# A change to a kernel

A Trainium2 kernel in Tile for eight cores. Each change is traced through the code before it is run; then its result is given, and at the end why.

## The inputs

From the reference program:

~~~python
D_MODEL = 1024
BATCH = 1
SEQ = 512
DEPTH = 2
GRID_W = 64
CTX_LEN = 256
N_MIXERS = 3
Q_BLOCK = 128
ROPE_BASE = 10000.0
NORM_EPS = 1e-6
DIFF_DH = 64
DIFF_HEADS = D_MODEL // (2 * DIFF_DH)
GQA_DH = 128
GQA_HEADS = D_MODEL // GQA_DH
GQA_KV_HEADS = max(GQA_HEADS // 4, 1)
GQA_GROUP = GQA_HEADS // GQA_KV_HEADS
GLA_HEADS = 4
GLA_DK = D_MODEL // 2
GLA_DV = D_MODEL
GLA_DK_H = GLA_DK // GLA_HEADS
GLA_DV_H = GLA_DV // GLA_HEADS
GLA_GATE_RANK = 16
GLA_TAU = 16.0
GLA_CHUNK = 64
FFN_HIDDEN = ((8 * D_MODEL // 3 + 255) // 256) * 256
N_A = len(range(0, DEPTH, N_MIXERS))
N_B = len(range(1, DEPTH, N_MIXERS))
N_C = len(range(2, DEPTH, N_MIXERS))
kernel_name = 'hybrid_diff_gqa_gla_prefix_dit'
~~~

The reference program's inputs, by name, type and shape, before any split over the cores:

~~~text
x: bfloat16 [1, 512, 1024]
c: bfloat16 [1, 1024]
ctx: bfloat16 [1, 256, 1024]
c_ctx: bfloat16 [1024]
ada_w: bfloat16 [2, 1024, 6144]
ada_b: bfloat16 [2, 6144]
norm1_g: bfloat16 [2, 1024]
norm2_g: bfloat16 [2, 1024]
ffn_w_gu: bfloat16 [2, 1024, 5632]
ffn_w_down: bfloat16 [2, 2816, 1024]
diff_w_in: bfloat16 [1, 1024, 3072]
diff_w_out: bfloat16 [1, 1024, 1024]
diff_q_norm: bfloat16 [1, 64]
diff_k_norm: bfloat16 [1, 64]
diff_lambda_q1: bfloat16 [1, 64]
diff_lambda_k1: bfloat16 [1, 64]
diff_lambda_q2: bfloat16 [1, 64]
diff_lambda_k2: bfloat16 [1, 64]
diff_subln: bfloat16 [1, 128]
gqa_w_in: bfloat16 [1, 1024, 1536]
gqa_w_out: bfloat16 [1, 1024, 1024]
gqa_q_norm: bfloat16 [1, 128]
gqa_k_norm: bfloat16 [1, 128]
gla_w_in: bfloat16 [0, 1024, 3072]
gla_gate_w1_fwd: bfloat16 [0, 1024, 16]
gla_gate_w2_fwd: bfloat16 [0, 16, 512]
gla_gate_b_fwd: bfloat16 [0, 512]
gla_gate_w1_bwd: bfloat16 [0, 1024, 16]
gla_gate_w2_bwd: bfloat16 [0, 16, 512]
gla_gate_b_bwd: bfloat16 [0, 512]
gla_out_norm: bfloat16 [0, 256]
gla_w_out: bfloat16 [0, 1024, 1024]
~~~

## The kernel

This version passes the check below. Parts that the changes do not touch are left out, as marked.

~~~python
import math
import numpy as np
import concourse.bass as bass
from concourse import mybir
from concourse.kernels.custom_comms.mesh import tile_mesh_einops_device
BF = mybir.dt.bfloat16
FH = mybir.dt.float16
F32 = mybir.dt.float32
FR = mybir.dt.float32r
ACTF = mybir.ActivationFunctionType
OP = mybir.AluOpType
AX = mybir.AxisListType
# ... lines 13 to 15 left out
LAMBDA_INIT = 0.2
NM = 32
N = 256
HID = 352
KT = [(0, 128), (128, 128), (256, 96)]
def input_shard_spec():
    return {
        "x": (None, ALL, None),
        "ctx": (None, ALL, None),
        "c": (None, ALL),
        "c_ctx": (ALL,),
        "ada_w": (None, ALL, None),
        "ffn_w_down": (None, ALL, None),
    }
def rope_tables(dh):
    q = dh // 4
    half = dh // 2
    inv = (10000.0 ** (-np.arange(0, half, 2, dtype=np.float32) / np.float32(half))).astype(np.float32)
    tok = np.arange(512)
    tok = tok.reshape(8, 2, 32).transpose(1, 0, 2).reshape(-1)
    cos = np.zeros((128, 512), np.float32)
    sin = np.zeros((128, 512), np.float32)
    for p in range(128):
        d = p % dh
        pos = (tok // 64 if d < half else tok % 64).astype(np.float32)
        ang = pos * inv[(d % half) % q]
        cos[p] = np.cos(ang)
        sign = -1.0 if (d % half) < q else 1.0
        sin[p] = sign * np.sin(ang)
    return cos, sin
def kernel(tc, ins, outs):
    nc = tc.nc
    out = outs[0][0] if len(outs[0].shape) == 3 else outs[0]
    cos0, sin0 = rope_tables(64)
    cos1, sin1 = rope_tables(128)
    tabs = {n: nc.inline_tensor(a, name=n) for n, a in dict(cos0=cos0, sin0=sin0, cos1=cos1, sin1=sin1).items()}
    eye = np.eye(128, dtype=np.float32)
    blk = np.zeros((128, 128), np.float32)
    blk[:64, :64] = 1
    blk[64:, 64:] = 1
    perm = np.zeros((128, 128), np.float32)
    for m in range(128):
        perm[m + 32 if (m % 64) < 32 else m - 32, m] = 1.0
    c16 = nc.inline_tensor(np.concatenate([eye, blk, perm, np.ones((128, 128), np.float32)], 1).astype(np.float16), name="c16")
    cf32 = nc.inline_tensor(np.concatenate([eye, perm], 1), name="cf32")
    def collective(dst, src, pattern, stream, a2a=False):
        kw = {"rearrange" if a2a else "repeat": pattern}
        tile_mesh_einops_device(tc, dst, src, replica_groups=GROUPS, stream=stream, **kw)
    pid = nc.sync.partition_id()
    with tc.sbuf_pool(name="w", bufs=1) as wp, tc.sbuf_pool(name="act", bufs=1) as ap, \
            tc.sbuf_pool(name="tmp", bufs=2) as tp, tc.psum_pool(name="ps", bufs=1) as pp, \
            tc.manual_schedule(engines={mybir.EngineType.PE, mybir.EngineType.Activation, mybir.EngineType.DVE,
                                        mybir.EngineType.Pool, mybir.EngineType.SP}):
        mark = {"pe": None}
        def mm(*a, **k):
            mark["pe"] = nc.tensor.matmul(*a, **k)
        def bank(shape, dt=F32):
            return pp.tile(shape, dt, name="b", tag="b", bufs=4)
        def load(dst, src, gate=True):
            d = nc.sync.dma_start(out=dst, in_=src)
            if gate and mark["pe"] is not None:
                tc.add_manual_dep(d.ins, mark["pe"].ins.name,
                                  mybir.DependencyInfo(mybir.DependencyClass.Sync, mybir.DependencyReason.DATA), reason="prefetch")
        cvec = ap.tile([128, 2], BF, name="cvec")
        with nc.allow_non_contiguous_dma(reason="two short vectors"):
            nc.sync.dma_start(out=cvec[:, 0:1], in_=ins["c"][:, :].rearrange("o p -> p o"))
            nc.scalar.dma_start(out=cvec[:, 1:2], in_=ins["c_ctx"][:].rearrange("(p o) -> p o", o=1))
        adaA = wp.tile([128, 2048], BF, name="adaA")
        adaB = wp.tile([128, 4096], BF, name="adaB", tag="wd1")
        adaC = wp.tile([128, 6144], BF, name="adaC", tag="gu1")
        nc.sync.dma_start(out=adaA[:], in_=ins["ada_w"][0, :, 0:2048])
        xin = ap.tile([96, 1024], BF, name="xin", tag="mine")
        nc.sync.dma_start(out=xin[0:32, :], in_=ins["ctx"][0])
        nc.sync.dma_start(out=xin[32:96, :], in_=ins["x"][0])
        cst = wp.tile([128, 512], FH, name="cst")
        nc.scalar.dma_start(out=cst[:], in_=c16[:, :])
        ident, blk16, perm16, one16 = (cst[:, i * 128:(i + 1) * 128] for i in range(4))
        vec = wp.tile([128, 128], BF, name="vec")
        nc.vector.memset(vec[:], 0.0)
        vecb = wp.tile([128, 128], BF, name="vecb")
# ... lines 96 to 101 stand in the diff
                return adaC[:, c * 128:(c + 1) * 128]
            return adaA[:, c * 128:(c + 1) * 128] if c < 16 else adaB[:, c * 128 - 2048:c * 128 - 1920]
        w0 = wp.tile([128, 8, 3, 128], BF, name="w0", tag="w0")
        def load_w0(j):
# ... lines 106 to 111 stand in the diff
        nc.vector.reciprocal(ce[:], ce[:])
        cs = ap.tile([128, 2], F32, name="cs")
        nc.vector.tensor_tensor(out=cs[:], in0=ce[:], in1=cvec[:], op=OP.mult)
        ch = ap.tile([128, 4], FH, name="ch")
        nc.vector.tensor_copy(ch[:, 0:2], cs[:])
        nc.vector.tensor_tensor(out=ch[:, 2:4], in0=cs[:], in1=ch[:, 0:2], op=OP.subtract)
        modT = wp.tile([128, 2, 48, 2], F32, name="modT")
        vT = wp.tile([128, 128], F32, name="vT")
        bT = wp.tile([128, 96], F32, name="bT")
        def mod_send(name, pieces):
            n = sum(c1 - c0 for _, c0, c1 in pieces)
            ps = bank([128, 96, 4])
            mine = ap.tile([128, n, 2], F32, name=f"mm{name}")
            every = ap.tile([128, 8, n, 2], F32, name=f"me{name}", tag="ys", bufs=2)
            i = 0
            for l, c0, c1 in pieces:
                for c in range(c0, c1):
                    mm(ps[:, i, :], lhsT=ada(l, c), rhs=ch[:], start=True, stop=True)
                    i += 1
            lo = ap.tile([128, n, 2], F32, name=f"ml{name}")
            nc.vector.tensor_copy(lo[:], ps[:, 0:n, 2:4])
            nc.vector.tensor_tensor(out=mine[:], in0=ps[:, 0:n, 0:2], in1=lo[:], op=OP.add)
            collective(every[:].rearrange("p r a b -> p r (a b)"), mine[:].rearrange("p a b -> p (a b)"), "R p f -> S p R f", "mod")
            return every
        def mod_recv_pool(pieces, every):
            for k in (4, 2, 1):
                nc.gpsimd.tensor_tensor(out=every[:, 0:k], in0=every[:, 0:k], in1=every[:, k:2 * k], op=OP.add)
            i = 0
            for l, c0, c1 in pieces:
                m = c1 - c0
                nc.gpsimd.tensor_tensor(out=modT[:, l, c0:c1, :], in0=every[:, 0, i:i + m, :],
                                        in1=bT[:, l * 48 + c0:l * 48 + c1].unsqueeze(2).to_broadcast([128, m, 2]), op=OP.add)
                i += m
        def mod_recv(name, pieces, every):
            i = 0
            for l, c0, c1 in pieces:
                m = c1 - c0
                red = ap.tile([128, m, 2], F32, name=f"mr{name}{l}")
                nc.vector.reduce_sum(red[:], every[:, :, i:i + m, :].rearrange("p r a b -> p a b r"), axis=AX.X)
                nc.vector.tensor_tensor(out=modT[:, l, c0:c1, :], in0=red[:],
                                        in1=bT[:, l * 48 + c0:l * 48 + c1].unsqueeze(2).to_broadcast([128, m, 2]), op=OP.add)
                i += m
# ... lines 154 to 159 stand in the diff
        pa = [(0, 0, 16)]
# ... lines 161 to 172 stand in the diff
            load(tab[n][:], tabs[n][:, :])
        lamv = ap.tile([128, 4, 64], BF, name="lamv")
        for j, n in enumerate(["diff_lambda_q1", "diff_lambda_k1", "diff_lambda_q2", "diff_lambda_k2"]):
            load(lamv[:, j, :], ins[n][:, :].to_broadcast([128, 64]))
        cf = wp.tile([128, 256], F32, name="cf")
        load(cf[:], cf32[:, :])
        identb = wp.tile([128, 128], BF, name="identb")
        nc.vector.tensor_copy(identb[:], ident)
        oneb = wp.tile([128, 128], BF, name="oneb")
        nc.vector.memset(oneb[:], 1.0)
        epsc = wp.tile([128, 1], F32, name="epsc")
        nc.vector.memset(epsc[:], EPS)
        xT = [ap.tile([128, 8, NM], F32, name=f"xT{c}") for c in range(3)]
        psx = bank([128, 8, 96], BF)
        for t in range(8):
            nc.tensor.transpose(psx[:, t, :], xin[:, t * 128:(t + 1) * 128], identb[0:96, 0:96])
        for c in range(3):
            (nc.vector.tensor_copy if c else nc.scalar.copy)(xT[c][:], psx[:, :, c * NM:(c + 1) * NM])
        sqs, hs, halls = {}, {}, {}
        def square(c):
            sqs[c] = tp.tile([128, 8, NM], BF, name="sq", tag="sq", bufs=3)
            nc.scalar.activation(sqs[c][:], xT[c][:], ACTF.Square)
        def norm_stats(c):
            ps = bank([128, NM])
            for t in range(8):
                mm(ps[:], lhsT=oneb[:], rhs=sqs[c][:, t, :], start=t == 0, stop=t == 7)
            rs = tp.tile([128, NM], F32, name="rs", tag="rs", bufs=3)
            nc.scalar.activation(rs[:], ps[:], ACTF.Ln, scale=1.0 / 1024, bias=epsc[:])
            nc.scalar.activation(rs[:], rs[:], ACTF.Exp, scale=-0.5)
            return rs
        def norm_gain(c, G):
            k = 1 if c == 0 else 0
            xn = tp.tile([128, 8, NM], F32, name="xn", tag="xn", bufs=3)
            nc.vector.tensor_tensor(out=xn[:], in0=xT[c][:], in1=G[:, :, k:k + 1].to_broadcast([128, 8, NM]), op=OP.mult)
# ... lines 207 to 213 stand in the diff
            collective(hall[:], h[:], "R p t f -> S p t R f", c)
            halls[c] = hall[:].rearrange("p t r f -> p t (r f)")
# ... lines 216 to 221 stand in the diff
        psv = bank([128, 128], BF)
        nc.tensor.transpose(psv[0:128, 0:32], vec[0:32, :], identb[0:32, 0:32])
        nc.vector.tensor_copy(vT[:, 0:32], psv[:, 0:32])
        vecp = wp.tile([128, 128], BF, name="vecp")
        for h in range(2):
            nc.gpsimd.tensor_copy(vecp[32:64, :].rearrange("p (a b f) -> p a b f", b=2, f=16)[:, :, h, :],
                                  vec[32:64, :].rearrange("p (a b f) -> p a b f", b=2, f=16)[:, :, 1 - h, :])
        psg = bank([128, 2, 32], BF)
        nc.tensor.transpose(psg[:, 0, :], vec[32:64, :], identb[32:64, 32:64])
        nc.tensor.transpose(psg[:, 1, :], vecp[32:64, :], identb[32:64, 32:64])
        gq = wp.tile([128, 4], F32, name="gq")
        gr = wp.tile([128, 4], F32, name="gr")
        nc.scalar.activation(gq[:, 0:1], psg[:, 0, 0:1], ACTF.Copy, scale=0.125)
        nc.scalar.copy(gq[:, 1:2], psg[:, 0, 1:2])
        nc.scalar.activation(gr[:, 0:1], psg[:, 1, 0:1], ACTF.Copy, scale=0.125)
        nc.scalar.copy(gr[:, 1:2], psg[:, 1, 1:2])
        nc.scalar.activation(gq[:, 2:3], psg[:, 0, 3:4], ACTF.Copy, scale=128 ** -0.5)
        nc.scalar.copy(gq[:, 3:4], psg[:, 0, 4:5])
        sg0 = wp.tile([128, 1], F32, name="sg0")
        nc.scalar.activation(sg0[:], psg[:, 0, 2:3], ACTF.Copy, scale=1.0 - LAMBDA_INIT)
        ropes = {}
        def build_rope(l):
            cg = wp.tile([128, 2, 2, N], F32, name=f"rcos{l}", tag="rcos")
            sg = wp.tile([128, 2, 2, N], F32, name=f"rsin{l}", tag="rsin")
            for dst, n, g in ((cg, "cos", gq), (sg, "sin", gr)):
                for j in range(2):
                    src = tab[f"{n}{l}"][:].rearrange("p (a f) -> p a f", a=2)
                    sc = g[:, 2 * l + j:2 * l + j + 1]
                    if l:
                        nc.gpsimd.tensor_scalar_mul(dst[:, :, j, :], src, sc)
                    else:
                        nc.scalar.activation(dst[:, :, j, :], src, ACTF.Copy, scale=sc)
            ropes[l] = (cg, sg)
# ... lines 255 to 261 stand in the diff
        ls = ap.tile([128, 2], F32, name="ls")
        nc.vector.reduce_sum(ls[:], lp[:], axis=AX.X)
        le = ap.tile([128, 2], F32, name="le")
        nc.scalar.activation(le[:], ls[:], ACTF.Exp)
        nlam = ap.tile([128, 1], F32, name="nlam")
        nc.vector.tensor_tensor(out=nlam[:], in0=le[:, 1:2], in1=le[:, 0:1], op=OP.subtract)
        nc.vector.tensor_scalar_add(nlam[:], nlam[:], -LAMBDA_INIT)
        build_rope(0)
        wo, gu, wd = {}, {}, {}
# ... lines 271 to 351 stand in the diff
            res, ns, L = st["S", l, c, i]
            n = len(res)
            rl = tp.tile([128, 2], F32, name="rl", tag="rl", bufs=4)
            nc.vector.reciprocal(rl[:, 0:n], L[:, 0:n])
            Ds = []
            for s in range(n):
                D = tp.tile([128, 128], FH, name="D", tag="D", bufs=6)
                if s == 0:
                    nc.vector.tensor_scalar_mul(D[:], ident, rl[:, 0:1])
                else:
                    nc.vector.tensor_scalar(out=D[:], in0=ident, scalar1=rl[:, 1:2], scalar2=nlam[:], op0=OP.mult, op1=OP.mult)
                Ds.append(D)
            st["D", l, c, i] = Ds
        def T(l, c, i):
            res, ns, L = st.pop(("S", l, c, i))
            Ds = st.pop(("D", l, c, i))
            nk = ns // 128
            aT = tp.tile([128, 6, 128], FH, name="aT", tag="aT", bufs=2)
            for k0 in range(0, nk, 3):
                k1 = min(k0 + 3, nk)
                pst = bank([128, 3, 128])
                for j in range(k0, k1):
                    for s in range(len(res)):
                        mm(pst[:, j - k0, :], lhsT=res[s][:, j * 128:(j + 1) * 128], rhs=Ds[s][:], start=s == 0, stop=s == len(res) - 1)
                (nc.vector.tensor_copy if k0 == 0 else nc.scalar.copy)(aT[:, k0:k1, :], pst[:, 0:k1 - k0, :])
            st["T", l, c, i] = aT, nk
        def PV(l, c, i):
            aT, nk = st.pop(("T", l, c, i))
            if i == 0:
                st["O", c] = bank([128, N])
            psO = st["O", c]
            for j in range(nk):
                mm(psO[:, i * 128:(i + 1) * 128], lhsT=v16[l][:, j, :], rhs=aT[:, j, :], start=j == 0, stop=j == nk - 1)
        def osq(l, c):
            sq = tp.tile([128, N], BF, name="osq", tag="osq")
            nc.scalar.activation(sq[:], st["O", c][:], ACTF.Square, scale=128 ** -0.5)
            st["osq", c] = sq
        def osend(l, c):
            psO = st.pop(("O", c))
            o = ap.tile([128, N], FH, name=f"o{c}", tag=f"o{c}")
            if l == 0:
                pst = bank([128, N])
                mm(pst[:], lhsT=oneb[:], rhs=st["osq", c][:], start=True, stop=True)
                rs = tp.tile([128, N], F32, name="ors", tag="ors")
                nc.scalar.activation(rs[:], pst[:], ACTF.Ln, bias=epsc[:])
                nc.scalar.activation(rs[:], rs[:], ACTF.Exp, scale=-0.5)
                nc.vector.scalar_tensor_tensor(out=o[:], in0=psO[:], scalar=sg0[:], in1=rs[:], op0=OP.mult, op1=OP.mult)
            else:
                nc.vector.tensor_copy(o[:], psO[:])
# ... lines 401 to 411 stand in the diff
            for t in range(8):
                for hd in range(8):
                    mm(ps[:, t, :], lhsT=wo[l][:, hd, t * 128:(t + 1) * 128], rhs=g[:, hd, :], start=hd == 0, stop=hd == 7)
            residual(c, ps, l, 2)
            square(c)
        def n2(l, c):
            norm_send(c, l, norm_stats(c), norm_gain(c, G2[l]), 3)
        def n1(c):
            norm_send(c, 1, norm_stats(c), norm_gain(c, G1[1]), 0)
        def up(l, c, kt):
            if kt == 0:
                st["a", c] = ap.tile([128, 3, N], FH, name=f"a{c}", tag=f"a{c}")
            a = st["a", c]
            c0, cn = KT[kt]
            ps = bank([128, 2, N])
            for g in range(2):
                for t in range(8):
                    mm(ps[0:cn, g, :], lhsT=gu[l][:, t, g, c0:c0 + cn], rhs=halls[c][:, t, :], start=t == 0, stop=t == 7)
            sg = tp.tile([128, N], F32, name="sg", tag="sg")
            nc.scalar.activation(sg[0:cn], ps[0:cn, 0, :], ACTF.Exp, scale=-1.0)
            nc.vector.tensor_scalar(out=sg[0:cn], in0=sg[0:cn], scalar1=1e18, scalar2=1.0, op0=OP.min, op1=OP.add)
            nc.scalar.activation(sg[0:cn], sg[0:cn], ACTF.Ln)
# ... lines 434 to 603 stand in the diff
        up(1, 2, 2)
# ... lines 605 to 621 stand in the diff
~~~

## The check

Each version is built for the chip and then run in the instruction-level simulator with its race detector on. The run must end, and the outputs must be finite and agree with the reference within bounds. A version can fail by a data race, a semaphore race, a deadlock, NaN or inf, wrong values, a read of memory that it has not written, or a refusal by the build. The simulator fills memory that was never written with NaN and refuses most reads of bytes that still belong to an earlier tile. Tile gives a tile its slot at its first write; tiles of one tag take their slots in the order in which the code first writes them, while other ready work may be reordered; a deadlock over slots is found when the kernel is built. The race detector takes semaphore waits and drains, with what follows from them, as order. Queue order serves between TensorE's matmuls and transposes, except in the row-tile case below; on another engine it does not order a compute instruction's write after an earlier compute instruction's read, whatever the distance. It also counts as data races, when nothing orders them, two engines on one PSUM bank and 32-partition quadrant, reads included; two matmuls from different row tiles of one tiling mode into one bank and quadrant; and two Pool instructions in which different Q7 cores both read or both write the same 16 partitions, the cores being counted from each operand's start partition. A wait on an engine's compute instruction covers its earlier compute instructions. Most reads of SBUF or PSUM bytes last written under another tensor's name are refused, padding included.

## Change 1, to the kernel above

~~~diff
--- before.py
+++ after.py
@@ -96,6 +96,7 @@
         nc.vector.memset(vecb[:], 0.0)
         nc.scalar.dma_start(out=vecb[0:96, :], in_=ins["ada_b"][:, :].rearrange("l (c f) -> (l c) f", f=128))
         nc.scalar.dma_start(out=vec[0:16, :], in_=ins["norm1_g"][:, :].rearrange("l (c f) -> (l c) f", f=128))
+        nc.scalar.dma_start(out=vec[16:32, :], in_=ins["norm2_g"][:, :].rearrange("l (c f) -> (l c) f", f=128))
         nc.scalar.preload_act_table_set("natural_log_exp_and_others")
         def ada(l, c):
             if l:
@@ -106,6 +107,11 @@
             load(w0[:, :, j, :], ins["diff_w_in"][0, :, bass.ds(pid * 128 + 1024 * j, 128)].rearrange("(k p) c -> p k c", p=128))
         load_w0(0)
         load_w0(1)
+        for j, n in enumerate(["diff_q_norm", "diff_k_norm"]):
+            for s in range(2):
+                nc.sync.dma_start(out=vec[32 + j:33 + j, 64 * s:64 * s + 64], in_=ins[n][:, :])
+        for j, n in enumerate(["diff_subln", "gqa_q_norm", "gqa_k_norm"]):
+            nc.sync.dma_start(out=vec[34 + j:35 + j, :], in_=ins[n][:, :])
         ce = ap.tile([128, 2], F32, name="ce")
         nc.scalar.activation(ce[:], cvec[:], ACTF.Exp, scale=-1.0)
         nc.vector.tensor_scalar_add(ce[:], ce[:], 1.0)
@@ -154,6 +160,10 @@
         G1 = [wp.tile([128, 8, 2], F32, name=f"G1{l}") for l in range(2)]
         G2 = [wp.tile([128, 8, 2], F32, name=f"G2{l}") for l in range(2)]
         def gain(dst, l, seg, row, e=nc.vector):
+            if e is nc.vector:
+                e.scalar_tensor_tensor(out=dst[:], in0=modT[:, l, seg * 8:seg * 8 + 8, :], scalar=1.0,
+                                       in1=vT[:, row:row + 8].unsqueeze(2).to_broadcast([128, 8, 2]), op0=OP.add, op1=OP.mult)
+                return
             e.tensor_scalar_add(dst[:], modT[:, l, seg * 8:seg * 8 + 8, :], 1.0)
             e.tensor_tensor(out=dst[:], in0=dst[:],
                                     in1=vT[:, row:row + 8].unsqueeze(2).to_broadcast([128, 8, 2]), op=OP.mult)
@@ -161,12 +171,6 @@
         pb = [(0, 16, 48), (1, 0, 48)]
         ea = mod_send("a", pa)
         load_w0(2)
-        nc.sync.dma_start(out=vec[16:32, :], in_=ins["norm2_g"][:, :].rearrange("l (c f) -> (l c) f", f=128))
-        for j, n in enumerate(["diff_q_norm", "diff_k_norm"]):
-            for s in range(2):
-                nc.sync.dma_start(out=vec[32 + j:33 + j, 64 * s:64 * s + 64], in_=ins[n][:, :])
-        for j, n in enumerate(["diff_subln", "gqa_q_norm", "gqa_k_norm"]):
-            nc.sync.dma_start(out=vec[34 + j:35 + j, :], in_=ins[n][:, :])
         tab = {}
         for n in ("cos0", "sin0"):
             tab[n] = tp.tile([128, 512], F32, name=n, tag="qn" if n == "cos0" else "rot")
@@ -207,7 +211,8 @@
             return xn
         def norm_send(c, l, rs, xn, seg):
             k = 1 if c == 0 else 0
-            nc.vector.tensor_tensor(out=xn[:], in0=xn[:], in1=rs[:].unsqueeze(1).to_broadcast([128, 8, NM]), op=OP.mult)
+            by = rs[:, :, k:k + 1] if len(rs.shape) == 3 else rs[:].unsqueeze(1)
+            nc.vector.tensor_tensor(out=xn[:], in0=xn[:], in1=by.to_broadcast([128, 8, NM]), op=OP.mult)
             h = ap.tile([128, 8, NM], FH, name=f"h{c}", tag=f"h{c}", bufs=2)
             nc.vector.tensor_tensor(out=h[:], in0=xn[:], in1=modT[:, l, seg * 8:seg * 8 + 8, k:k + 1].to_broadcast([128, 8, NM]), op=OP.add)
             hall = ap.tile([128, 8, 8, NM], FH, name=f"hall{c}", tag=f"hall{c}", bufs=2)
@@ -216,6 +221,11 @@
         for c in range(3):
             square(c)
         rss = [norm_stats(c) for c in range(3)]
+        xrs = []
+        for c in range(3):
+            xr = tp.tile([128, 8, NM], F32, name="xr", tag="xn", bufs=3)
+            nc.vector.tensor_tensor(out=xr[:], in0=xT[c][:], in1=rss[c][:].unsqueeze(1).to_broadcast([128, 8, NM]), op=OP.mult)
+            xrs.append(xr)
         psv = bank([128, 128], BF)
         nc.tensor.transpose(psv[:], vecb[:], identb[:])
         nc.vector.tensor_copy(bT[:], psv[:, 0:96])
@@ -255,7 +265,7 @@
         mod_recv("a", pa, ea)
         gain(G1[0], 0, 1, 0)
         for c in range(3):
-            norm_send(c, 0, rss[c], norm_gain(c, G1[0]), 0)
+            norm_send(c, 0, G1[0], xrs[c], 0)
         lp = ap.tile([128, 2, 64], F32, name="lp")
         lamv4 = lamv[:].rearrange("p (a b) f -> p a b f", b=2)
         nc.vector.tensor_tensor(out=lp[:], in0=lamv4[:, :, 0, :], in1=lamv4[:, :, 1, :], op=OP.mult)
@@ -271,81 +281,91 @@
         qk16 = {l: ap.tile([128, 3, 2, N], FH if l else FR, name=f"qk{l}") for l in range(2)}
         v16 = {l: ap.tile([128, 6, 128], FH, name=f"v{l}") for l in range(2)}
         st = {}
-        def qk_mm(l, c, W):
-            ps = bank([128, 2, N])
-            j0 = 1 if (l == 1 and c == 0) else 0
-            for j in range(j0, 2):
+        def qk_mm(l, c, W, js=(0, 1)):
+            if ("ps", c) not in st:
+                st["ps", c] = bank([128, 2, N])
+            ps = st["ps", c]
+            a, b = js[0], js[-1] + 1
+            for j in js:
                 for t in range(8):
                     mm(ps[:, j, :], lhsT=W[:, t, j, :], rhs=halls[c][:, t, :], start=t == 0, stop=t == 7)
+            qh = None
+            if c and l:
+                qh = tp.tile([128, 2, N], FH, name="qh", tag="qh")
+                nc.scalar.copy(qh[:, a:b], ps[:, a:b])
             sq = tp.tile([128, 2, N], FH, name="qsq", tag="qsq")
-            nc.scalar.activation(sq[:, j0:, :], ps[:, j0:, :], ACTF.Square, scale=0.125 if l == 0 else 128 ** -0.5)
-            rot = qn = None
-            if c:
-                cg, sg = ropes[l]
-                qn = tp.tile([128, 2, N], F32, name="qn", tag="qn")
-                rot = tp.tile([128, 2, N], F32, name="rot", tag="rot")
-                if l == 0:
-                    nc.vector.stream_shuffle(rot[:], ps[:], [(i + 16) % 32 for i in range(32)])
-                    nc.vector.tensor_tensor(out=qn[:], in0=ps[:], in1=cg[:, c - 1], op=OP.mult)
-                    nc.vector.tensor_tensor(out=rot[:], in0=rot[:], in1=sg[:, c - 1], op=OP.mult)
-                    nc.vector.tensor_tensor(out=qn[:], in0=qn[:], in1=rot[:], op=OP.add)
-                else:
-                    qh = tp.tile([128, 2, N], FH, name="qh", tag="qsq")
-                    nc.scalar.copy(qh[:], ps[:])
-                    nc.vector.tensor_tensor(out=qn[:], in0=ps[:], in1=cg[:, c - 1], op=OP.mult)
-                    rot = (rot, qh)
-            st["qk", c] = (ps, sq, j0, rot, qn)
+            nc.scalar.activation(sq[:, a:b], ps[:, a:b], ACTF.Square, scale=0.125 if l == 0 else 128 ** -0.5)
+            st["qk", c, js] = (sq, qh)
+        def qk_rope(l, c, js=(0, 1)):
+            ps = st["ps", c]
+            a, b = js[0], js[-1] + 1
+            cg, sg = ropes[l]
+            qn = tp.tile([128, 2, N], F32, name="qn", tag="qn")
+            rot = tp.tile([128, 2, N], F32, name="rot", tag="rot")
+            src = ps
+            if l:
+                src = bank([128, 2, N])
+                mm(src[:, a:b], lhsT=perm16, rhs=st["qk", c, js][1][:, a:b], start=True, stop=True)
+            else:
+                nc.vector.stream_shuffle(rot[:, a:b], ps[:, a:b], [(i + 16) % 32 for i in range(32)])
+                src = rot
+            nc.vector.tensor_tensor(out=qn[:, a:b], in0=ps[:, a:b], in1=cg[:, c - 1, a:b], op=OP.mult)
+            nc.vector.tensor_tensor(out=rot[:, a:b], in0=src[:, a:b], in1=sg[:, c - 1, a:b], op=OP.mult)
+            nc.vector.tensor_tensor(out=qn[:, a:b], in0=qn[:, a:b], in1=rot[:, a:b], op=OP.add)
+            st["rope", c, js] = qn
         def v_mm(l, c, W):
             ps = bank([128, 2, 128])
             for i in range(2):
                 for t in range(8):
                     mm(ps[:, i, :], lhsT=halls[c][:, t, i * 128:(i + 1) * 128], rhs=W[:, t, 2, :], start=t == 0, stop=t == 7)
             nc.scalar.copy(v16[l][:, 2 * c:2 * c + 2, :], ps[:])
-        def qk_post(l, c):
-            ps, sq, j0, rot, qn = st.pop(("qk", c))
+        def qk_stat(l, c, js=(0, 1)):
+            sq, _ = st["qk", c, js]
+            a, b = js[0], js[-1] + 1
             pst = bank([128, 2, N])
-            mm(pst[:, j0:, :], lhsT=blk16 if l == 0 else one16, rhs=sq[:, j0:, :], start=True, stop=True)
+            mm(pst[:, a:b], lhsT=blk16 if l == 0 else one16, rhs=sq[:, a:b], start=True, stop=True)
             rs = tp.tile([128, 2, N], F32, name="qrs", tag="qrs")
-            nc.scalar.activation(rs[:, j0:, :], pst[:, j0:, :], ACTF.Ln, bias=epsc[:])
-            nc.scalar.activation(rs[:, j0:, :], rs[:, j0:, :], ACTF.Exp, scale=-0.5)
+            nc.scalar.activation(rs[:, a:b], pst[:, a:b], ACTF.Ln, bias=epsc[:])
+            nc.scalar.activation(rs[:, a:b], rs[:, a:b], ACTF.Exp, scale=-0.5)
+            st["rs", c, js] = rs
+        def qk_fin(l, c, js=(0, 1)):
+            rs = st["rs", c, js]
+            a, b = js[0], js[-1] + 1
             q16 = qk16[l][:, c, :, :]
-            if l == 1 and c:
-                rot, qh = rot
-                psr = bank([128, 2, N])
-                mm(psr[:], lhsT=perm16, rhs=qh[:], start=True, stop=True)
-                nc.vector.tensor_tensor(out=rot[:], in0=psr[:], in1=ropes[l][1][:, c - 1], op=OP.mult)
-                nc.vector.tensor_tensor(out=qn[:], in0=qn[:], in1=rot[:], op=OP.add)
             if c == 0:
-                for j in range(1, j0 - 1, -1):
-                    nc.vector.scalar_tensor_tensor(out=q16[:, j, :], in0=ps[:, j, :], scalar=gq[:, 2 * l + j:2 * l + j + 1], in1=rs[:, j, :],
-                                                   op0=OP.mult, op1=OP.mult)
+                for j in reversed(js):
+                    nc.vector.scalar_tensor_tensor(out=q16[:, j, :], in0=st["ps", c][:, j, :], scalar=gq[:, 2 * l + j:2 * l + j + 1],
+                                                   in1=rs[:, j, :], op0=OP.mult, op1=OP.mult)
             else:
-                nc.vector.tensor_tensor(out=q16[:], in0=qn[:], in1=rs[:], op=OP.mult)
+                nc.vector.tensor_tensor(out=q16[:, a:b], in0=st["rope", c, js][:, a:b], in1=rs[:, a:b], op=OP.mult)
+            if 0 in js or (l == 1 and c == 0):
+                st.pop(("ps", c))
         def S(l, c, i):
             chunks = (0,) if (l == 0 and c == 0) else (0, 1, 2)
             ns = len(chunks) * N
             qk = qk16[l]
             subs = 2 if l == 0 else 1
-            pss = [pp.tile([128, 1024], F32, name="s", tag="s", bufs=2) for _ in range(subs)]
             qs = slice(i * 128, (i + 1) * 128)
-            if l == 0:
-                for a in range(0, len(chunks), 2):
-                    b = min(a + 2, len(chunks))
-                    for s in range(2):
-                        pr = slice(64 * s, 64 * s + 64)
-                        mm(pss[s][:, a * N:b * N].rearrange("p (a f) -> p a f", f=N), lhsT=qk[pr, c, 0, qs], rhs=qk[pr, a:b, 1, :], start=True, stop=True)
+            L = tp.tile([128, 2], F32, name="L", tag="L", bufs=4)
+            nm = tp.tile([128, 2], F32, name="nm", tag="nm", bufs=4)
+            if len(chunks) == 1:
+                both = pp.tile([128, 2, 512], F32, name="s", tag="s", bufs=2)
+                pss = [both[:, s, 0:N] for s in range(2)]
             else:
-                for a in range(0, len(chunks), 2):
-                    b = min(a + 2, len(chunks))
-                    mm(pss[0][:, a * N:b * N].rearrange("p (a f) -> p a f", f=N), lhsT=qk[:, c, 0, qs], rhs=qk[:, a:b, 1, :], start=True, stop=True)
+                pss = [pp.tile([128, 1024], F32, name="s", tag="s", bufs=2)[:, 0:ns] for _ in range(subs)]
+            for a in range(0, len(chunks), 2):
+                b = min(a + 2, len(chunks))
+                for s in range(subs):
+                    pr = slice(64 * s, 64 * s + 64) if subs == 2 else slice(0, 128)
+                    mm(pss[s][:, a * N:b * N].rearrange("p (a f) -> p a f", f=N), lhsT=qk[pr, c, 0, qs], rhs=qk[pr, a:b, 1, :], start=True, stop=True)
+            if len(chunks) == 1:
+                nc.vector.reduce_max(nm[:], both[:, :, 0:N], axis=AX.X, negate=True)
             res = []
-            L = tp.tile([128, 2], F32, name="L", tag="L", bufs=4)
             for s in range(subs):
-                ps = pss[s]
-                nm = tp.tile([128, 1], F32, name="nm", tag="nm", bufs=4)
-                nc.vector.reduce_max(nm[:], ps[:, 0:ns], axis=AX.X, negate=True)
+                if len(chunks) > 1:
+                    nc.vector.reduce_max(nm[:, s:s + 1], pss[s], axis=AX.X, negate=True)
                 P = tp.tile([128, 768], FH, name="P", tag="P", bufs=6)
-                nc.scalar.activation(P[:, 0:ns], ps[:, 0:ns], ACTF.Exp, bias=nm[:], accum_out=L[:, s:s + 1])
+                nc.scalar.activation(P[:, 0:ns], pss[s], ACTF.Exp, bias=nm[:, s:s + 1], accum_out=L[:, s:s + 1])
                 res.append(P)
             st["S", l, c, i] = res, ns, L
         def DG(l, c, i):
@@ -401,11 +421,12 @@
             og = ap.tile([128, 8, NM], FH, name=f"og{c}", tag=f"og{c}")
             collective(og[:], o[:].rearrange("p (s f) -> p s f", s=8), "R p S f -> S p R f", c, a2a=True)
             st["og", c] = og
-        def residual(c, ps, l, seg):
+        def residual(c, ps, l, seg, t0=0, n=8):
             k = 1 if c == 0 else 0
-            t = tp.tile([128, 8, NM], F32, name="rt", tag="rt", bufs=2)
-            nc.vector.tensor_tensor(out=t[:], in0=ps[:], in1=modT[:, l, seg * 8:seg * 8 + 8, k:k + 1].to_broadcast([128, 8, NM]), op=OP.mult)
-            nc.vector.tensor_tensor(out=xT[c][:], in0=xT[c][:], in1=t[:], op=OP.add)
+            t = tp.tile([128, n, NM], F32, name="rt", tag="rt", bufs=2)
+            g = modT[:, l, seg * 8 + t0:seg * 8 + t0 + n, k:k + 1]
+            nc.vector.tensor_tensor(out=t[:], in0=ps[:], in1=g.to_broadcast([128, n, NM]), op=OP.mult)
+            nc.vector.tensor_tensor(out=xT[c][:, t0:t0 + n, :], in0=xT[c][:, t0:t0 + n, :], in1=t[:], op=OP.add)
         def oproj(l, c):
             g = st.pop(("og", c))
             ps = bank([128, 8, NM])
@@ -434,170 +455,221 @@
             nc.scalar.activation(sg[0:cn], sg[0:cn], ACTF.Exp, scale=-1.0)
             nc.vector.tensor_tensor(out=sg[0:cn], in0=ps[0:cn, 0, :], in1=sg[0:cn], op=OP.mult)
             nc.vector.tensor_tensor(out=a[0:cn, kt, :], in0=sg[0:cn], in1=ps[0:cn, 1, :], op=OP.mult)
-        def down(l, c):
+        def down(l, c, parts=1):
             a = st["a", c]
-            ys = ap.tile([128, 8, 8, NM], FH, name="ys", tag="ys", bufs=2)
-            for t in range(0, 8, 2):
-                ps = bank([128, 2, N])
+            n = 8 // parts
+            for h in range(parts):
+                ys = ap.tile([128, 8, n, NM], FH, name="ys", tag="ys", bufs=2)
+                pss = [bank([128, 2, N]) for _ in range(n // 2)]
                 for u in range(2):
                     for kt, (c0, cn) in enumerate(KT):
-                        mm(ps[:, u, :], lhsT=wd[l][0:cn, kt, (t + u) * 128:(t + u + 1) * 128], rhs=a[0:cn, kt, :], start=kt == 0, stop=kt == 2)
-                src = ps[:].rearrange("p u (s f) -> p s u f", s=8)
-                if t % 4:
-                    nc.vector.tensor_copy(ys[:, :, t:t + 2, :], src)
-                else:
-                    nc.scalar.copy(ys[:, :, t:t + 2, :], src)
-            yr = ap.tile([128, 8, 8, NM], FH, name="yr", tag="yr", bufs=2)
-            collective(yr[:].rearrange("p r t f -> p r (t f)"), ys[:].rearrange("p s t f -> p s (t f)"), "R p S f -> S p R f", c, a2a=True)
-            st["y", c] = yr
-        def ysum(l, c):
-            yr = st.pop(("y", c))
-            ps = bank([128, 8, NM])
+                        for v in range(n // 2):
+                            t = h * n + 2 * v + u
+                            mm(pss[v][:, u, :], lhsT=wd[l][0:cn, kt, t * 128:(t + 1) * 128], rhs=a[0:cn, kt, :], start=kt == 0, stop=kt == 2)
+                for v in range(n // 2):
+                    src = pss[v][:].rearrange("p u (s f) -> p s u f", s=8)
+                    (nc.vector.tensor_copy if v % 2 else nc.scalar.copy)(ys[:, :, 2 * v:2 * v + 2, :], src)
+                yr = ap.tile([128, 8, n, NM], FH, name="yr", tag="yr", bufs=2)
+                collective(yr[:].rearrange("p r t f -> p r (t f)"), ys[:].rearrange("p s t f -> p s (t f)"), "R p S f -> S p R f",
+                           c if h == 0 else "half", a2a=True)
+                st["y", c, h] = yr
+        def ysum(l, c, h=0, parts=1):
+            yr = st.pop(("y", c, h))
+            n = 8 // parts
+            ps = bank([128, n, NM])
             for r in range(8):
                 mm(ps[:], lhsT=ident, rhs=yr[:, r, :, :], start=r == 0, stop=r == 7)
-            residual(c, ps, l, 5)
+            residual(c, ps, l, 5, h * n, n)
             if l == 0:
                 square(c)
-        def load_wo(l):
-            wo[l] = wp.tile([128, 8, 1024], BF, name=f"wo{l}", tag=f"wo{l}")
+        queue = []
+        def ld(n):
+            for _ in range(n):
+                dst, src = queue.pop(0)()
+                load(dst, src)
+        def want(store, key, shape, tag, pieces):
+            def one(dst_of, src):
+                def go():
+                    if key not in store:
+                        store[key] = wp.tile(shape, BF, name=f"w_{tag}_{key}", tag=tag)
+                    return dst_of(store[key]), src
+                return go
+            for dst_of, src in pieces:
+                queue.append(one(dst_of, src))
+        def want_wo(l):
             src = ins["diff_w_out" if l == 0 else "gqa_w_out"][0].rearrange("(k p) c -> p k c", p=128)
-            for i in range(0, 8, 2):
-                load(wo[l][:, i:i + 2, :], src[:, i:i + 2, :])
-        def load_gu(l):
-            gu[l] = wp.tile([128, 8, 2, HID], BF, name=f"gu{l}", tag=f"gu{l}")
+            want(wo, l, [128, 8, 1024], f"wo{l}", [((lambda t, i=i: t[:, i:i + 2, :]), src[:, i:i + 2, :]) for i in range(0, 8, 2)])
+        def want_gu(l):
+            pieces = []
             for g in range(2):
                 src = ins["ffn_w_gu"][l, :, bass.ds(pid * HID + 2816 * g, HID)].rearrange("(k p) c -> p k c", p=128)
-                for i in range(0, 8, 4):
-                    load(gu[l][:, i:i + 4, g, :], src[:, i:i + 4, :])
-        def load_wd(l):
-            wd[l] = wp.tile([128, 3, 1024], BF, name=f"wd{l}", tag=f"wd{l}")
-            load(wd[l][:, 0:2, :], ins["ffn_w_down"][l, 0:256, :].rearrange("(k p) c -> p k c", p=128))
-            load(wd[l][0:96, 2, :], ins["ffn_w_down"][l, 256:352, :])
-        def load_w1():
+                pieces += [((lambda t, i=i, g=g: t[:, i:i + 4, g, :]), src[:, i:i + 4, :]) for i in range(0, 8, 4)]
+            want(gu, l, [128, 8, 2, HID], f"gu{l}", pieces)
+        def want_wd(l):
+            pieces = [((lambda t, i=i, n=n: t[0:n, i, :]), ins["ffn_w_down"][l, i * 128:i * 128 + n, :]) for i, n in enumerate([128, 128, 96])]
+            want(wd, l, [128, 3, 1024], f"wd{l}", pieces)
+        ws = {0: w0}
+        def want_w1():
             kv = pid // 4
-            w1 = wp.tile([128, 8, 3, 128], BF, name="w1", tag="w0")
-            for j, off in enumerate([pid * 128, kv * 128 + 1024, kv * 128 + 1280]):
-                load(w1[:, :, j, :], ins["gqa_w_in"][0, :, bass.ds(off, 128)].rearrange("(k p) c -> p k c", p=128))
-            return w1
+            want(ws, 1, [128, 8, 3, 128], "w0",
+                 [((lambda t, j=j: t[:, :, j, :]), ins["gqa_w_in"][0, :, bass.ds(off, 128)].rearrange("(k p) c -> p k c", p=128))
+                  for j, off in enumerate([pid * 128, kv * 128 + 1024, kv * 128 + 1280])])
+        want_wo(0)
+        want_gu(0)
+        want_wd(0)
+        want_w1()
+        want_wo(1)
+        want_gu(1)
+        want_wd(1)
         qk_mm(0, 0, w0)
         for h in range(2):
             load(adaB[:, h * 2048:(h + 1) * 2048], ins["ada_w"][0, :, (h + 1) * 2048:(h + 2) * 2048])
         for h in range(3):
             load(adaC[:, h * 2048:(h + 1) * 2048], ins["ada_w"][1, :, h * 2048:(h + 1) * 2048])
         v_mm(0, 0, w0)
-        qk_post(0, 0)
+        qk_stat(0, 0)
+        qk_fin(0, 0)
         qk_mm(0, 1, w0)
+        qk_rope(0, 1)
+        v_mm(0, 1, w0)
+        qk_stat(0, 1)
+        qk_fin(0, 1)
         S(0, 0, 0)
-        v_mm(0, 1, w0)
-        qk_post(0, 1)
-        qk_mm(0, 2, w0)
-        load_wo(0)
+        S(0, 0, 1)
+        qk_mm(0, 2, w0, (1,))
+        qk_mm(0, 2, w0, (0,))
+        ld(4)
+        qk_rope(0, 2, (1,))
+        qk_stat(0, 2, (1,))
+        qk_fin(0, 2, (1,))
         DG(0, 0, 0)
-        S(0, 0, 1)
+        v_mm(0, 2, w0)
+        DG(0, 0, 1)
+        qk_rope(0, 2, (0,))
+        qk_stat(0, 2, (0,))
         T(0, 0, 0)
-        v_mm(0, 2, w0)
-        qk_post(0, 2)
-        DG(0, 0, 1)
+        T(0, 0, 1)
+        qk_fin(0, 2, (0,))
+        S(0, 1, 0)
+        ld(3)
         PV(0, 0, 0)
-        T(0, 0, 1)
         PV(0, 0, 1)
         osq(0, 0)
-        S(0, 1, 0)
         eb = mod_send("b", pb)
-        load_gu(0)
         DG(0, 1, 0)
         osend(0, 0)
         S(0, 1, 1)
         T(0, 1, 0)
-        load_wd(0)
+        ld(1)
         DG(0, 1, 1)
         S(0, 2, 0)
         PV(0, 1, 0)
+        ld(2)
         T(0, 1, 1)
         mod_recv_pool(pb, eb)
         gain(G2[0], 0, 4, 16, nc.gpsimd)
         gain(G1[1], 1, 1, 8, nc.gpsimd)
         gain(G2[1], 1, 4, 24, nc.gpsimd)
         DG(0, 2, 0)
-        oproj(0, 0)
         S(0, 2, 1)
         PV(0, 1, 1)
         osq(0, 1)
-        n2(0, 0)
+        oproj(0, 0)
         T(0, 2, 0)
+        ld(1)
         DG(0, 2, 1)
         osend(0, 1)
+        n2(0, 0)
         PV(0, 2, 0)
         T(0, 2, 1)
         PV(0, 2, 1)
         osq(0, 2)
-        w1 = load_w1()
-        oproj(0, 1)
+        ld(1)
         osend(0, 2)
-        n2(0, 1)
         for n in ("cos1", "sin1"):
             tab[n] = tp.tile([128, 512], F32, name=n, tag="qn" if n == "cos1" else "rot")
             load(tab[n][:], tabs[n][:, :])
-        up(0, 0, 0)
         psg = bank([128, 2])
         nc.tensor.matmul(psg[:], lhsT=cf[:, 128:256], rhs=gq[:, 2:4], start=True, stop=True)
         nc.vector.tensor_copy(gr[:, 2:4], psg[:])
+        oproj(0, 1)
+        up(0, 0, 0)
+        n2(0, 1)
+        build_rope(1)
         up(0, 0, 1)
-        build_rope(1)
+        ld(1)
         oproj(0, 2)
         up(0, 0, 2)
+        ld(1)
         n2(0, 2)
-        load_wo(1)
         up(0, 1, 0)
         down(0, 0)
+        ld(1)
         up(0, 1, 1)
+        ld(1)
         up(0, 1, 2)
-        load_gu(1)
+        ld(1)
         ysum(0, 0)
         up(0, 2, 0)
+        ld(1)
         down(0, 1)
-        load_wd(1)
         n1(0)
         up(0, 2, 1)
+        ld(1)
         up(0, 2, 2)
+        ld(1)
         ysum(0, 1)
         down(0, 2)
+        w1 = ws[1]
         n1(1)
-        qk_mm(1, 0, w1)
+        qk_mm(1, 0, w1, (1,))
         v_mm(1, 0, w1)
-        qk_post(1, 0)
+        qk_stat(1, 0, (1,))
+        qk_fin(1, 0, (1,))
+        ysum(0, 2)
         qk_mm(1, 1, w1)
+        ld(1)
+        n1(2)
+        qk_rope(1, 1)
+        qk_stat(1, 1)
         v_mm(1, 1, w1)
-        ysum(0, 2)
-        qk_post(1, 1)
-        n1(2)
-        qk_mm(1, 2, w1)
-        v_mm(1, 2, w1)
-        qk_post(1, 2)
+        qk_fin(1, 1)
+        qk_mm(1, 2, w1, (1,))
+        ld(1)
+        qk_rope(1, 2, (1,))
+        qk_stat(1, 2, (1,))
+        qk_mm(1, 2, w1, (0,))
+        qk_fin(1, 2, (1,))
         S(1, 1, 0)
         S(1, 1, 1)
+        qk_rope(1, 2, (0,))
+        qk_stat(1, 2, (0,))
+        v_mm(1, 2, w1)
         DG(1, 1, 0)
+        qk_fin(1, 2, (0,))
+        S(1, 2, 0)
         T(1, 1, 0)
-        S(1, 2, 0)
         DG(1, 1, 1)
         PV(1, 1, 0)
         T(1, 1, 1)
-        S(1, 2, 1)
         DG(1, 2, 0)
         PV(1, 1, 1)
         osend(1, 1)
+        S(1, 2, 1)
         T(1, 2, 0)
+        PV(1, 2, 0)
         DG(1, 2, 1)
-        PV(1, 2, 0)
+        ld(1)
+        oproj(1, 1)
         T(1, 2, 1)
+        n2(1, 1)
         PV(1, 2, 1)
         osend(1, 2)
-        oproj(1, 1)
-        n2(1, 1)
+        up(1, 1, 0)
         oproj(1, 2)
+        up(1, 1, 1)
         n2(1, 2)
-        for kt in range(3):
-            up(1, 1, kt)
+        up(1, 1, 2)
         up(1, 2, 0)
         down(1, 1)
         up(1, 2, 1)
@@ -605,17 +677,20 @@
         mine = ap.tile([64, 1024], BF, name="mine", tag="mine")
         every = wp.tile([64, 8, 1024], BF, name="every", tag="wo0")
         outr = out.rearrange("(r k i) d -> k i r d", r=8, k=2)
-        def final(c):
+        def final(c, hs=(0, 1), stream=None):
             pr = slice((c - 1) * 32, c * 32)
-            for half in range(2):
+            for half in hs:
                 ps = bank([32, 512])
                 for t in range(4):
                     nc.tensor.transpose(ps[:, t * 128:(t + 1) * 128], xT[c][:, half * 4 + t, :], cf[:, 0:128])
                 (nc.vector.tensor_copy if half else nc.scalar.copy)(mine[pr, half * 512:(half + 1) * 512], ps[:])
-            collective(every[pr], mine[pr, :], "R p f -> S p R f", c)
-            nc.sync.dma_start(out=outr[c - 1], in_=every[pr])
+            f = slice(hs[0] * 512, hs[-1] * 512 + 512)
+            collective(every[pr, :, f], mine[pr, f], "R p f -> S p R f", stream or c)
+            nc.sync.dma_start(out=outr[c - 1][:, :, f], in_=every[pr, :, f])
         ysum(1, 1)
-        down(1, 2)
+        down(1, 2, 2)
         final(1)
-        ysum(1, 2)
-        final(2)
+        ysum(1, 2, 0, 2)
+        final(2, (0,))
+        ysum(1, 2, 1, 2)
+        final(2, (1,), "half")
~~~

### Trace

1. Inventory, hunk by hunk.
- Hunks 1, 2 and 4: the loads of `vec[16:32]`, `vec[32:34]` and `vec[34:37]` move earlier.
- Hunk 3: the vector `gain` becomes one `scalar_tensor_tensor`.
- Hunks 5 to 7: `norm_send` accepts a 3-D gain, and `xr` tiles join tag `xn`.
- Hunk 8: `qk_mm`, `qk_rope`, `qk_stat` and `qk_fin` take `js`, `qh` gets its own tag, and `S` uses a shared `both` tile and a two-column `nm`.
- Hunk 9: `residual` handles a range of t.
- Hunk 10: `down` and `ysum` gain parts, weight loads become a `queue` drained by `ld(n)`, and the schedule is rewritten.
- Hunk 11: the last output is sent in two halves, with stream `"half"`.

2. `vec` loads. `nc.vector.memset(vec[:], 0.0)` stands before all of them, and Tile orders the overlapping writes. The reads, the transposes of `vec[0:32]` and `vec[32:64]` and the Pool copies into `vecp`, come later. Rows 37 to 63 hold the zeros of the memset. Nothing is left unwritten.

3. First norm. `rss[c]` multiplies `xT[c]` into `xr`, then `norm_send(c, 0, G1[0], xrs[c], 0)` takes `by = rs[:, :, k:k + 1]`, shape [128, 8, 1], broadcast to 32. The product x·rs·G is the old one in another order. Three `xr` tiles fill three `xn` slots, and the next `xn` is written in `n2(0, 0)`, after their last reads. The new `gain` computes (mod + 1)·vT with both inputs in SBUF from partition 0, so the operands are legal.

4. Can the split `qk_mm(0, 2, ...)` harm its bank? j=1 is finished (t 0..7), then j=0 starts with `start=True` in the same 2 KiB bank. The Trainium skill's page on PSUM says that flag clears bits and not data, and group j=1 is already closed, so its sums stay. The Square that reads j=1 and the later matmuls on j=0 are two engines on one bank of one tile, which Tile serializes. Halves `a:b` of `sq`, `qn`, `rot` and `qrs` are written and read with the same bounds.

5. `S` with one chunk: `both` is [128, 2, 512] fp32, so s=0 and s=1 lie 2048 bytes apart, in two banks. The row tiles 0-63 and 64-127 therefore write different banks. With three chunks each s has its own 4 KiB tile, two banks each. `nm[:, s:s + 1]` is written by the joint or the single reduce before the Exp reads it; for l=1 only column 0 is used.

6. Bank slots, tag `b`, four. From `qk_mm(0, 2, w0, (1,))` the `ps` tile lives to `qk_rope(0, 2, (0,))`; beside it come one `pst` or `v_mm` bank at a time. Each O tile lives from its first `PV` to `osend`, with T and oproj banks beside it, at most three. `down(0, 0)` takes all four at once: no O tile is live then, and the banks of `oproj(0, 2)` and `up(0, 1, 0)` have their last readers earlier. `down(0, 1)`, `down(0, 2)` and `down(1, 1)` stand the same, and `down(1, 2, 2)` takes two per half. No cycle appears.

7. SBUF, since `qh` adds 2048 bytes. Per partition, with small tiles padded to 32 bytes: `wp` about 94464 (the large ones are `wo0` and `wo1` 32768, `gu0` 11264, `gu1` 12288, `wd0` 6144, `wd1` 8192, the ropes 8192, `w0` 6144, `adaA` 4096). `ap` is about 74128 (`hall` 24576, `ys` 10240, `qk` 9216, `yr` 8192, `a` 4608 among them). `tp` is about 42752. Together 211344, against about 212992. It is tight, but fits.

8. The weight queue. Does every piece get loaded? Pieces in order: `wo0` 4, `gu0` 4, `wd0` 3, `w1` 3, `wo1` 4, `gu1` 4, `wd1` 3, hence 25.
The `ld` calls, running total:
- `ld(4)` 4 (`wo0` complete); `ld(3)` after `S(0, 1, 0)` 7; after `T(0, 1, 0)` 8 (`gu0` complete).
- `ld(2)` 10; after `T(0, 2, 0)` 11 (`wd0` complete).
- After `osq(0, 2)` 12, `up(0, 0, 1)` 13, `up(0, 0, 2)` 14 (`w1` complete).
- After `down(0, 0)` 15, `up(0, 1, 1)` 16, `up(0, 1, 2)` 17, `up(0, 2, 0)` 18 (`wo1` complete).
- After `up(0, 2, 1)` 19, `up(0, 2, 2)` 20, `qk_mm(1, 1, w1)` 21, `qk_mm(1, 2, w1, (1,))` 22 (`gu1` complete).
- After `DG(1, 2, 1)`, `ld(1)` 23.
There is no further `ld`: the hunk runs unbroken up to `up(1, 2, 2)`, and the last hunk has none. Pieces 24 and 25 stay in `queue`.

9. Consequence. Piece 23 is `t[0:128, 0, :]` of `wd1`, so `wd[1]` exists and Python raises no KeyError. `t[0:128, 1, :]` and `t[0:96, 2, :]` are never written. The removed `load_wd(1)` had filled all three. `down(1, 1)` runs `for kt, (c0, cn) in enumerate(KT)` with `lhsT=wd[l][0:cn, kt, ...]`; at kt=1 it reads bytes 2048 to 4095 of the slot. Tag `wd1` previously held `adaB`, 8192 bytes wide, so those bytes were last written under `adaB` by the `ada_w` loads. That is a read of another tile's data, which the simulator refuses. The region is finite in content, yet the owner differs.

10. Remaining places. `w1 = ws[1]` follows load 12, so the key exists, and its slot `w0` had its last reader in `v_mm(0, 2, w0)`. `st["ps", 0]` is popped for l=1 by the `l == 1 and c == 0` clause, and `qk[:, 0, 0]` of layer 1 is never used as a query. The half slices of `final` match in `mine`, `every` and `outr`; whether the helper takes a new stream name is not printed, though `"mod"` is already a string.

11. Weighing. Banks, slots and space close. The queue shortfall does not depend on any schedule: 23 loads for 25 pieces leave two thirds of the second layer's down weights unloaded. The forecast is that the build goes through and the simulator stops in `down(1, 1)` at kt=1, on a read of bytes of `wd1` that still belong to `adaB`.

Verdict before the run: it reads memory that it has not written, or goes out of bounds (chance of passing: 3 in 100).

### Result

The version read memory that it had not written, or went out of bounds.

~~~text
concourse.bass_interp.WorkerFailure: Worker process crashed during simulation: 1 (exit code 1), 2 (exit code 1), 3 (exit code 1), 4 (exit code 1), 5 (exit code 1), 6 (exit code 1), 7 (exit code 1), 8 (exit code 1)
Worker 1 raised RuntimeError: Attempt to read data for sbuf tensor w_wd1_1_1923 (id: 251) accessed memory that's potentially conflicting with
- adaB_114 (line 84, id: 8)
(The other workers' errors are in this exception's `raised`, and on stderr.)
~~~

## Trying a fix

Step 9 found this fault: `w_wd1_1_1923` is `wd[1]`, and `adaB_114`, line 84, is the old owner of its slot. Step 8 gives the count, 23 loads for 25 pieces. A repair must load the last two before `down(1, 1)`; the last `ld` can take them.

~~~diff
--- before.py
+++ after.py
@@ -660,5 +660,5 @@
         PV(1, 2, 0)
         DG(1, 2, 1)
-        ld(1)
+        ld(3)
         oproj(1, 1)
         T(1, 2, 1)
~~~

The total becomes 25, so the queue ends empty and all three pieces of `wd1` are written before `down(1, 1)` is reached. No tile or byte of space is added, and the readers of `adaB` lie far back in `mod_send`. What remains is code the stop may have hidden: the interleaved `down(1, 2, 2)` and the `"half"` stream with its two collectives. Their slices and banks match on paper, so a pass is likely. Chance of passing: 86 in 100.

The patched version passed the check.

The run confirms the cause: with `ld(3)` all 25 pieces are issued before `down(1, 1)`, and the check passes. This cures the fault. It adds no explicit order beyond the gate in `load`, and it undoes no part of the change; all three pieces of `wd1` are now issued at one point. The halves in `down(1, 2, 2)` and stream `"half"` passed with the rest, but no run tested them alone; the patched version was not run on a chip.

## Why change 1 failed

The deciding rule comes from the check's statement: most reads of SBUF or PSUM bytes last written under another tensor's name are refused. The whole-tensor call `load_wd(1)` had protected these lines without any count to keep.

A chip would be harmed (not run): by the code alone, kt 1 and 2, 224 of 352 rows of the down weights, would be modulation weights, giving wrong outputs without an error.

The trace in hindsight. Steps 8 and 9 decided it, and both hold, as does the forecast of step 11.

Step 7 has one wrong sum: "`ap` is about 74128" should be 74080 under its own 32-byte padding, so "Together 211344" becomes 211296. The conclusion, below 212992, stands.

The simulator was reached, so the build accepted the space and the slots (steps 6 and 7). Step 10's doubt over the stream `"half"` rested on an unprinted helper; the patched version passed with that stream.

To carry over. When whole-tensor loads become a queue drained by scattered calls, count, before each consumer, the pieces drained against the place in the queue of the last piece that the consumer reads. A partly filled tile raises no Python error, and in a reused slot it reads the earlier tile's bytes.
